# A change to a kernel

A Trainium2 kernel in raw Bass. Each change is traced through the code before it is run; then its result is given, and at the end why.

## The inputs

From the reference program:

~~~python
D_MODEL = 1024
BATCH = 1
SEQ = 256
DEPTH = 2
GRID_W = 64
RMS_EPS = 1e-6
LB_FLOOR = 1e-12
MASK_VALUE = -1e30
A_DK = 128
A_DV = A_DK
A_WIDTH = D_MODEL // 2
A_HEADS = A_WIDTH // A_DK
HGRN_CHUNK = 32
B_DH = 64
B_WIDTH = D_MODEL - A_WIDTH
B_HEADS = B_WIDTH // B_DH
NA_KR = 8
NA_KC = 16
C_CONFIGS = ((128, 1), (512, 4), (2048, 16))
C_GROUPS = len(C_CONFIGS)
C_DH = 64
C_WIDTH = D_MODEL // 2
C_HPG = C_WIDTH // C_DH
ATTN_BLOCK = 128
POOL_WINDOWS = (2, 4, 8, 16)
POOL_CH = D_MODEL - C_WIDTH
POOL_GC = POOL_CH // len(POOL_WINDOWS)
D_FF = ((8 * D_MODEL // 3 + 255) // 256) * 256
FFN_CONV = 3
EVEN_IN = 5 * A_WIDTH + 3 * B_WIDTH
ODD_IN = 3 * C_GROUPS * C_WIDTH + POOL_CH
MIX_W = D_MODEL
N_EVEN = (DEPTH + 1) // 2
N_ODD = DEPTH // 2
kernel_name = 'hybrid_hgrn2_natten_dilated_pool_encoder'
F32 = jnp.float32
_drawn_inputs = setup_inputs
def setup_inputs(seed: int = 0) -> dict:
    key = jax.random.key(seed)
    ks = jax.random.split(key, 20)
    nrm = lambda k, shape, s=1.0: s * jax.random.normal(k, shape, F32)
    return {
        'x': nrm(ks[0], (BATCH, SEQ, D_MODEL)),
        'c': nrm(ks[1], (BATCH, D_MODEL)),
        'ada_w': nrm(ks[2], (DEPTH, D_MODEL, 6 * D_MODEL), 0.5 * D_MODEL ** -0.5),
        'ada_b': nrm(ks[3], (DEPTH, 6 * D_MODEL), 0.02),
        'norm_mix_g': 1.0 + nrm(ks[4], (DEPTH, D_MODEL), 0.1),
        'norm_ffn_g': 1.0 + nrm(ks[5], (DEPTH, D_MODEL), 0.1),
        'even_w_in': nrm(ks[6], (N_EVEN, D_MODEL, EVEN_IN), D_MODEL ** -0.5),
        'even_w_out': nrm(ks[7], (N_EVEN, MIX_W, D_MODEL), MIX_W ** -0.5),
        'hgrn_lb_logits': nrm(ks[8], (N_EVEN, A_WIDTH)),
        'hgrn_norm_g': 1.0 + nrm(ks[9], (N_EVEN, A_DV), 0.1),
        'na_rpb': nrm(ks[10], (N_EVEN, B_HEADS, 2 * NA_KR - 1, 2 * NA_KC - 1), 0.1),
        'odd_w_in': nrm(ks[11], (N_ODD, D_MODEL, ODD_IN), D_MODEL ** -0.5),
        'odd_w_out': nrm(ks[12], (N_ODD, MIX_W, D_MODEL), MIX_W ** -0.5),
        'pool_w': nrm(ks[13], (N_ODD, len(POOL_WINDOWS), POOL_GC, POOL_GC), POOL_GC ** -0.5),
        'pool_scale': 1.0 + nrm(ks[14], (N_ODD, POOL_CH), 0.1),
        'ffn_w_up': nrm(ks[15], (DEPTH, D_MODEL, 2 * D_FF), D_MODEL ** -0.5),
        'ffn_conv_w': nrm(ks[16], (DEPTH, FFN_CONV, D_FF), FFN_CONV ** -0.5),
        'ffn_conv_b': nrm(ks[17], (DEPTH, D_FF), 0.02),
        'ffn_w_down': nrm(ks[18], (DEPTH, D_FF, D_MODEL), D_FF ** -0.5),
        'final_norm_g': 1.0 + nrm(ks[19], (D_MODEL,), 0.1),
    }
def setup_inputs(seed=0):
    import zlib
    import numpy as np
    out = dict(_drawn_inputs(seed))
    spreads = {}
    factors = {'hgrn_norm_g': 3.635, 'na_rpb': 8.0, 'pool_scale': 3.041, 'ffn_conv_b': 8.0}
    for name, (base, spread) in spreads.items():
        noise = np.random.default_rng([zlib.crc32(name.encode()), seed]).standard_normal(out[name].shape)
        drawn = base * np.exp(spread * noise) if base else spread * noise
        out[name] = __import__('jax').numpy.asarray(drawn.astype(out[name].dtype))
    for name, factor in factors.items():
        out[name] = (out[name] * factor).astype(out[name].dtype)
    return out
~~~

## The kernel

This version passes the check below. Parts that the changes do not touch are left out, as marked.

~~~python
from contextlib import ExitStack
from functools import partial
import numpy as np
import concourse.bass as bass
from concourse import mybir
ALU = mybir.AluOpType
ACT = mybir.ActivationFunctionType
AX_X = mybir.AxisListType.X
F32 = mybir.dt.float32
F32R = mybir.dt.float32r
I32 = mybir.dt.int32
P = 128
D = 1024
T = 256
KT = D // P
TT = T // P
# ... lines 17 to 20 left out
FT = D_FF // P
GRID_W, NA_KR, NA_KC = 64, 8, 16
NA_HEADS, DH = 8, 64
A_HEADS = 4
# ... lines 25 to 27 left out
SCALE = DH ** -0.5
# ... lines 29 to 32 left out
N_EI, N_EO, N_UP, N_DN, N_OI, N_OO = 16, 4, FT, FT // 2, 20, 4
# ... lines 34 to 41 left out
LEVELS = (1, 2, 4, 8, 16, 32, 64, 128)
GLA_STEPS = 1 + len(LEVELS)
GLA_DONE = 2 * GLA_STEPS - 1
SB = 64
SMALL = 1 + LEVELS.index(SB)
STEPS = 16
PAIRS = STEPS // 2
# ... lines 49 to 53 left out
C_NAT = C_HMEAN + P
# ... lines 55 to 58 left out
C_ALL = C_INV + 4 * T
V_C, V_ADAB = 0, 8
# ... lines 61 to 68 left out
def shape_constants():
# ... lines 70 to 75 left out
    half, b = p // 64, p % 64
# ... lines 77 to 101 left out
def encoder(nc, x, c, ada_w, ada_b, norm_mix_g, norm_ffn_g, even_w_in, even_w_out, hgrn_lb_logits, hgrn_norm_g,
            na_rpb, odd_w_in, odd_w_out, pool_w, pool_scale, ffn_w_up, ffn_conv_w, ffn_conv_b, ffn_w_down,
            final_norm_g, consts_in, out):
    with ExitStack() as ctx:
# ... lines 106 to 115 left out
        def sem(name):
            return ctx.enter_context(nc.semaphore(name))
# ... lines 118 to 125 left out
        consts = sb("consts", [P, C_ALL])
# ... lines 127 to 136 left out
        pstat = sb("pstat", [P, 4, 3, 2])
# ... lines 138 to 144 left out
        K = 1024
# ... lines 146 to 155 left out
        ze = at("ze", [P, N_EI, 512], F32, arena)
        nbias = at("nbias", [P, NA_HEADS, 6, GRID_W], F32, arena + 32 * K)
        ns = at("ns", [P, 4, T], F32, arena + 44 * K)
        npt = at("npt", [P, 2, 2, T], F32, arena + 48 * K)
        diag = at("diag", [P, A_HEADS * TT, SB], F32, arena + 20 * K)
        att = at("att", [P, A_HEADS, TT, T], F32, arena + 32 * K)
        qk = at("qk", [P, 4, A_HEADS * T], F32, arena + 52 * K)
        own_k = at("own_k", [P, A_HEADS * T], F32, h_at + 4 * K)[:]
        o_sq = at("o_sq", [P, A_HEADS * T], F32, arena + 44 * K)[:]
        o_rms = at("o_rms", [P, A_HEADS * T], F32, h_at + 8 * K)[:]
# ... lines 166 to 175 left out
        PADW = T + 16
        pu = at("pu", [P, 4, PADW], F32, arena + 52 * K)
        s2 = at("s2", [P, 4, PADW], F32, arena + 52 * K + 4352)
        s4 = at("s4", [P, 3, PADW], F32, arena + 52 * K + 2 * 4352)
        s8 = at("s8", [P, 2, PADW], F32, arena + 52 * K + 2 * 4352 + 3264)
        pmean = at("pmean", [P, 4, T], F32, arena + 52 * K)
        cs_low = at("cs_low", [P, 2, ROW], F32, arena + 66 * K)
        cs = [cs_low[:, 0, :], cs_low[:, 1, :], mod_acc[:, 3072:3072 + ROW], mod_acc[:, 3072 + ROW:3072 + 2 * ROW]]
        late_raw = at("late_raw", [P, 2, 1024], F32, arena + 52 * K)
        late_home = [ada_raw[:, 0, :], ada_raw[:, 1, :], late_raw[:, 0, :], late_raw[:, 1, :]]
        late_slot = [j % 4 if j < 12 else j % 2 for j in range(24)]
        fin = work[:, 0:KT // 2, :].rearrange("p k t -> p (k t)").rearrange("p (k f) -> p k f", f=P)
        y_tok = at("y_tok", [P, TT, D], F32, arena + 52 * K)
# ... lines 189 to 195 stand in the diff
        qT = ze[:, 0:2, :].rearrange("p u n -> p (u n)")
        fT = [ze[:, 2:4, :].rearrange("p u n -> p (u n)"), ze[:, 4:6, :].rearrange("p u n -> p (u n)")]
        tot = [ze[:, 2:6, :].rearrange("p u n -> p (u n)")]
        tot += [at(f"tot{n}", [P, 2 * A_HEADS * T >> n], F32, h_at + o)[:]
                for n, o in ((1, 0), (2, 12 * K), (3, 14 * K), (4, 15 * K), (5, 15 * K + 512), (6, 15 * K + 768))]
        gT = ze[:, 8:10, :].rearrange("p u n -> p (u n)")
        s_ident, s_const, s_x, s_rows = sem("s_ident"), sem("s_const"), sem("s_x"), sem("s_rows")
        bias_turned, bias_kept = sem("bias_turned"), sem("bias_kept")
        s_bias, s_odd, s_out = sem("s_bias"), sem("s_odd"), sem("s_out")
        first_landed = [sem(f"first_landed{k}") for k in range(KT)]
        w_landed = [sem(f"w_landed{i}") for i in range(RAW)]
        s_hi, s_lo, w_used = sem("s_hi"), sem("s_lo"), sem("w_used")
        ada_landed = [sem(f"ada_landed{i}") for i in range(2)]
        rest_landed = [sem(f"rest_landed{i}") for i in range(2)]
        late_landed = [sem(f"late_landed{i}") for i in range(4)]
        last_landed = [sem(f"last_landed{i}") for i in range(2)]
        ada_used, acc_zeroed, mod_summed, mod_ready = sem("ada_used"), sem("acc_zeroed"), sem("mod_summed"), sem("mod_ready")
        rows_turned, vecs_ready, x_turned, x_ready, cact_ready = (
            sem("rows_turned"), sem("vecs_ready"), sem("x_turned"), sem("x_ready"), sem("cact_ready"))
        gain_ready, norm_sq, norm_sum, rstd_ready, norm_mul, h_hi_ready, h_lo_ready = (
            sem("gain_ready"), sem("norm_sq"), sem("norm_sum"), sem("rstd_ready"), sem("norm_mul"), sem("h_hi_ready"),
            sem("h_lo_ready"))
        rms_ready, gla_rms, rstd_spread = sem("rms_ready"), sem("gla_rms"), sem("rstd_spread")
        sq_added, half_used, sq_summed, fin_ready = sem("sq_added"), sem("half_used"), sem("sq_summed"), sem("fin_ready")
        z_evicted, x_updated, dve_chain = sem("z_evicted"), sem("x_updated"), sem("dve_chain")
        conv_mid, conv_taps, silu_ready, hid_ready, hid_hi_ready, hid_lo_ready = (
            sem("conv_mid"), sem("conv_taps"), sem("silu_ready"), sem("hid_ready"), sem("hid_hi_ready"),
            sem("hid_lo_ready"))
        scored, shifted, exp_done, turned, probs_kept, attended, out_taken, out_turned, out_placed = (
            sem("scored"), sem("shifted"), sem("exp_done"), sem("turned"), sem("probs_kept"), sem("attended"),
            sem("out_taken"), sem("out_turned"), sem("out_placed"))
        wrapped = sem("wrapped")
        lb_diff, lb_exp, lb_ready, gate_act, gates_ready, gla_done, diag_taken, att_copied, att_ready = (
            sem("lb_diff"), sem("lb_exp"), sem("lb_ready"), sem("gate_act"), sem("gates_ready"),
            sem("gla_done"), sem("diag_taken"),
            sem("att_copied"), sem("att_ready"))
        gla_out, gla_sq, gla_mean, gla_normed = sem("gla_out"), sem("gla_sq"), sem("gla_mean"), sem("gla_normed")
        own_ready, gla_grown = sem("own_ready"), sem("gla_grown")
        down_summed, mod_gathered, mod_kept = sem("down_summed"), sem("mod_gathered"), sem("mod_kept")
        pool_step, pool_mixed, pool_taken = sem("pool_step"), sem("pool_mixed"), sem("pool_taken")
        y_turned, y_copied = sem("y_turned"), [[sem(f"y_copied{t}{half}") for half in (0, 1)] for t in range(TT)]
        def stream(eng, first, count, unroll, step):
            trips = count // unroll
            if trips > 1:
# ... lines 240 to 247 left out
        def grow(eng, first, side, n, c):
            h, half = LEVELS[n], A_HEADS * T // 2
            to = qk[:, first:first + 2, c * half:(c + 1) * half].rearrange("p a (b two h) -> p a b two h", two=2,
                                                                            h=h)[:, :, :, side, :]
            total = tot[n].rearrange("p (d q) -> p d q", d=2)[:, :, c * half // h:(c + 1) * half // h]
            total = total.rearrange("p d (b two) -> p d b two", two=2)[:, :, :, 1 - side]
            return eng.tensor_tensor(to, to, total.unsqueeze(3).to_broadcast([P, 2, half // (2 * h), h]), ALU.mult)
        def side_of(a, h, side):
            return a.rearrange("p (b two h) -> p b two h", two=2, h=h)[:, :, side, :]
        block = ctx.enter_context(nc.Block())
        @block.sync
        def _(sp):
            sp.dma_start(consts[:, :C_HMEAN], consts_in[:, :C_HMEAN]).then_inc(s_ident, 16)
# ... lines 261 to 275 left out
            def load(i, n, src, halves_of="k"):
# ... lines 277 to 279 left out
                if halves_of == "k":
                    k = src.shape[1]
                    dst = w_raw[:, slot, :].rearrange("p (k n) -> p k n", k=k)
                    for part in (slice(0, k // 2), slice(k // 2, k)):
                        sp.dma_start(dst[:, part, :], src[:, part, :]).then_inc(w_landed[slot], 16)
                else:
                    dst = w_raw[:, slot, :].rearrange("p (k h n) -> p k h n", k=KT, h=2)
                    for h in (0, 1):
                        sp.dma_start(dst[:, :, h, :], src[:, :, h, :]).then_inc(w_landed[slot], 16)
# ... lines 289 to 303 left out
            sp.dma_start(consts[:, C_HMEAN:C_DIST], consts_in[:, C_HMEAN:C_DIST]).then_inc(s_const, 16)
            rpb_rows = 2 * NA_KC - 1
            for rr in (0, 1):
                first = (NA_KR - 1 - 2 - rr) * rpb_rows + NA_KC - 1 - (GRID_W - 1)
                src = bass.AP(na_rpb.tensor, na_rpb.offset + first,
                              [[1, GRID_W], [(2 * NA_KR - 1) * rpb_rows, NA_HEADS], [1, RPB_RUN]])
                sp.dma_start(nflip[rr * GRID_W:(rr + 1) * GRID_W, :, 0:RPB_RUN], src).then_inc(s_bias, 16)
# ... lines 311 to 344 left out
            for half in (0, 1):
                for t in range(TT):
                    cols = slice(half * 512, (half + 1) * 512)
# ... lines 348 to 351 left out
        def _(pool):
            def tile_in(l, k, q, slot, i2, t2):
                pool.wait_ge(ada_used, i2 * 2 + 2 * t2 + slot - 1)
                src = ada_w[l].rearrange("(k p) n -> k p n", p=P)[bass.ds(k, 1), :, q:q + 1024]
# ... lines 356 to 367 left out
            def link(ins):
                done[0] += 1
                ins.then_inc(pool_step, 1)
                pool.wait_ge(pool_step, done[0])
# ... lines 372 to 383 left out
            for h in range(A_HEADS):
                cols = slice(h * T, (h + 1) * T)
                ins = pool.tensor_scalar(qT[:, cols], qT[:, cols], lbt[:, 5, h:h + 1], None, ALU.mult)
            link(ins)
            for d in (0, 1):
                for h in range(A_HEADS):
                    cols = slice(h * T, (h + 1) * T)
# ... lines 391 to 393 left out
            for h in range(A_HEADS):
                cols = slice(h * T, (h + 1) * T)
# ... lines 396 to 442 left out
        def _(act):
            def split_hi(i, n, parts=(0, 1)):
# ... lines 445 to 449 left out
                for half in parts:
                    part = slice(half * UNIT // 2, (half + 1) * UNIT // 2)
                    nc.scalar.activation(w_hi[:, n % SPLIT, part], w_raw[:, n % RAW, part], ACT.Copy).then_inc(s_hi, 1)
# ... lines 453 to 459 left out
            def rms(idx):
                act.wait_ge(norm_sum, idx + 1)
                if idx:
                    to, frm = rcol[:, idx, :], aux[:, 0, 0:TT]
                else:
                    to, frm = rstd[:], aux[:, 0, 0:T]
                nc.scalar.activation(to, frm, ACT.Sqrt, bias=consts[:, C_EPS:C_EPS + 1]).then_inc(rms_ready, 1)
# ... lines 467 to 474 left out
            nc.scalar.activation(vecs[:, 0:V_ALL], aux[:, 0, 0:V_ALL], ACT.Copy).then_inc(vecs_ready, 1)
            act.wait_ge(vecs_ready, 1)
            nc.scalar.activation(cact[:], vecs[:, V_C:V_C + KT], ACT.Silu).then_inc(cact_ready, 1)
            for b in range(4):
                act.wait_ge(x_turned, b + 1)
                nc.scalar.activation(xT[:, 2 * b:2 * b + 2, :].rearrange("p k t -> p (k t)"), big[:, b, :],
                                     ACT.Copy).then_inc(x_ready, 1)
# ... lines 482 to 487 left out
            def in_step(first, zbuf, scale):
                def step(i, n):
                    act.wait_ge(w_used, i * 4 + n + 1)
                    to = zbuf[:, bass.ds(i * 4 + (n - first), 1), :].rearrange("p u n -> p (u n)")
                    nc.scalar.activation(to, acc[:, (n - first) % 2, :], ACT.Copy, scale=scale).then_inc(z_evicted, 1)
# ... lines 493 to 496 left out
            stream(act, EI, 12, 4, in_step(EI, ze, 1.0))
            act.wait_ge(lb_diff, 1)
            nc.scalar.activation(lbt[:, 1, :], lbt[:, 0, :], ACT.Exp).then_inc(lb_exp, 1)
            act.wait_ge(z_evicted, 10)
            for n in range(EI + 12, EI + N_EI):
                in_step(EI, ze, 1.0)(0, n)
                d = n - EI - 12
                if d == 0:
                    act.wait_ge(bias_kept, NA_HEADS)
                if d < 2:
                    nc.scalar.activation(qk[:, 3 * d, :], fT[d], ACT.Sigmoid, scale=-1.0).then_inc(gate_act, 1)
                    act.wait_ge(gate_act, 2 * d + 1)
                    nc.scalar.activation(fT[d], fT[d], ACT.Sigmoid).then_inc(gate_act, 1)
                elif d == 2:
                    nc.scalar.activation(qT, qT, ACT.Silu).then_inc(gate_act, 1)
            def attend_even(p):
# ... lines 513 to 519 stand in the diff
                    split_hi(0, EO, (p - 4,))
                if p in (6, 7):
                    split_hi(0, EO + 1, (p - 6,))
                r = p - 1
                if 0 <= r < PAIRS:
                    act.wait_ge(turned, 2 * r + 2)
                    if r >= 2:
                        act.wait_ge(attended, 2 * r - 2)
                    nc.scalar.activation(npt[:, r % 2].rearrange("p b k -> p (b k)"), aux[:, r % 2, :], ACT.Copy).then_inc(
                        probs_kept, 2)
                r = p - 2
                if r >= 0:
# ... lines 532 to 543 stand in the diff
            flat = att[:].rearrange("p h t n -> p h (t n)")
            for row, col in ((0, SB), (0, 7 * SB), (SB, 0), (SB, 6 * SB)):
                nc.scalar.activation(flat[row:row + SB, :, col:col + SB], big[row:row + SB, :, col:col + SB], ACT.Copy)
            act.wait_ge(gla_done, GLA_DONE)
            nc.scalar.activation(flat[:, 0:2, P:T + P], aux[:, 0, :].rearrange("p (h n) -> p h n", h=2), ACT.Copy).then_inc(att_copied, 1)
            for b in (0, 1):
                act.wait_ge(gla_out, b + 1)
                nc.scalar.activation(work[:, 2 * b:2 * b + 2, :].rearrange("p k t -> p (k t)"), big[:, b, :],
                                     ACT.Copy).then_inc(gla_sq, 1)
                nc.scalar.activation(o_sq[:, b * 512:(b + 1) * 512], big[:, b, :], ACT.Square).then_inc(gla_sq, 1)
            for b in (0, 1):
                act.wait_ge(gla_mean, b + 1)
                nc.scalar.activation(o_rms[:, b * 512:(b + 1) * 512], aux[:, b, :], ACT.Sqrt,
                                     bias=consts[:, C_EPS:C_EPS + 1]).then_inc(gla_rms, 1)
            for b in (0, 1):
                act.wait_ge(gla_normed, b + 1)
                nc.scalar.activation(h_hi[:, 2 * b:2 * b + 2, :], work[:, 2 * b:2 * b + 2, :], ACT.Copy).then_inc(h_hi_ready, 1)
# ... lines 561 to 572 left out
            def ffn(l, first_up, first_down, idx):
                norm(idx, mods[:, l, 24:32])
                def up_step(i, n):
# ... lines 576 to 590 left out
                    nc.scalar.activation(hid_hi[:, bass.ds(i * 4 + u, 1), :].rearrange("p u n -> p (u n)"),
                                         hid[:, a, :], ACT.Copy).then_inc(hid_hi_ready, 1)
# ... lines 593 to 602 left out
            def dilated(s):
                base, r = STEPS, s - 2
                if 0 <= r < STEPS:
                    act.wait_ge(turned, base + r + 1)
                    if r >= 2:
                        act.wait_ge(attended, base + r - 1)
                    nc.scalar.activation(cpt[:, r % 2, :], aux[:, r % 2, 0:ROW], ACT.Copy).then_inc(probs_kept, 1)
                if s < STEPS:
                    act.wait_ge(shifted, base + s + 1)
                    nc.scalar.activation(cs[s % 4], cs[s % 4], ACT.Exp, bias=stat[:, s % 4, 1:2],
                                         accum_out=stat[:, s % 4, 2:3]).then_inc(exp_done, 1)
                if s >= 5 and s % 2:
                    j = (s - 5) // 2
                    act.wait_ge(out_turned, j + 1)
                    nc.scalar.activation(by_residue(work[:, j // 2, :])[:, 2 * (j % 2):2 * (j % 2) + 2, :],
                                         big[:, 3, 0:P].rearrange("p (r b) -> p r b", r=2), ACT.Copy).then_inc(out_placed, 1)
            def odd_step(p):
                n, u, bank = OI + p, ODD[p], acc[:, p % 2, :]
                act.wait_ge(w_used, n + 1)
                if u < 14:
                    nc.scalar.activation(zo[:, u, :], bank, ACT.Copy, scale=SCALE if u < 6 else 1.0).then_inc(z_evicted, 1)
                elif u < 18:
                    for side in (0, 1):
                        lane = slice(64 * side, 64 * side + 64)
# ... lines 627 to 653 left out
            for s in range(BESIDE_ENDS, STEPS + 4):
# ... lines 655 to 659 left out
                if s in (12, STEPS + 3):
                    half = 0 if s == 12 else 1
# ... lines 662 to 675 left out
        def _(dve):
            chained = [0]
            def link(ins):
                chained[0] += 1
                ins.then_inc(dve_chain, 1)
                dve.wait_ge(dve_chain, chained[0])
# ... lines 682 to 700 left out
            def take_mods(e, l, first, count, bank):
                dve.wait_ge(mod_summed, e + 1)
                at = 48 * l + first
                cols = slice(V_ADAB + at, V_ADAB + at + count)
# ... lines 705 to 710 left out
            def reciprocal_rms(idx):
                dve.wait_ge(rms_ready, idx + 1)
                if idx:
                    dve.reciprocal(rcol[:, idx, :], rcol[:, idx, :]).then_inc(rstd_ready, 1)
                    dve.wait_ge(rstd_spread, idx)
                else:
                    dve.reciprocal(rstd[:], rstd[:]).then_inc(rstd_ready, 1)
                    dve.wait_ge(rstd_ready, idx + 1)
            LAG = 2
            def norm(idx, shift, order=lambda a: (a, a)):
# ... lines 721 to 724 left out
                for step in range(KT + LAG):
                    if step < KT:
                        dve.scalar_tensor_tensor(out=order(work[:, step, :])[0], in0=order(xT[:, step, :])[1],
                                                 scalar=gain[:, idx, step:step + 1], in1=order(by_token)[1], op0=ALU.mult,
                                                 op1=ALU.mult).then_inc(norm_mul, 1)
# ... lines 730 to 742 left out
            for k in range(KT):
                dve.wait_ge(first_landed[k], 16)
                if k == 0:
                    dve.tensor_scalar(sums, ada_first[k], cact[:, 0:1], None, ALU.mult).then_inc(ada_used, 1)
                else:
                    dve.wait_ge(ada_used, k)
                    dve.scalar_tensor_tensor(out=sums, in0=ada_first[k], scalar=cact[:, k:k + 1], in1=sums,
                                             op0=ALU.mult, op1=ALU.add).then_inc(ada_used, 1)
# ... lines 751 to 772 left out
            def keep_bias(first, last):
                for b in range(first, last):
                    dve.wait_ge(bias_turned, b + 1)
                    mask = consts[:, C_NAT:C_NAT + GRID_W].unsqueeze(1).to_broadcast([P, 6, GRID_W])
                    dve.tensor_tensor(nbias[:, b], big[:, b % 4, 0:6 * GRID_W].rearrange("p (e c) -> p e c", c=GRID_W), mask,
                                      ALU.add).then_inc(bias_kept, 1)
# ... lines 779 to 782 left out
            keep_bias(0, 4)
            in_step(EI + 10, (12, 13))
            in_step(EI + 11, (14, 15))
            keep_bias(4, NA_HEADS)
            for n, tiles in ((12, (16, 17)), (13, (18,)), (14, (19,)), (15, ())):
                in_step(EI + n, tiles)
            dve.wait_ge(lb_exp, 1)
            link(dve.reciprocal(lbt[:, 2, :], lbt[:, 1, :]))
            link(dve.tensor_tensor(lbt[:, 3, :], lbt[:, 1, :], lbt[:, 2, :], ALU.mult))
            link(dve.tensor_tensor(lbt[:, 0, :], lbt[:, 3, :], lbt[:, 3, :], ALU.subtract))
            dve.tensor_scalar(lbt[:, 4, :], lbt[:, 0, :], LB_FLOOR, None, ALU.max)
            dve.tensor_scalar(lbt[:, 5, :], lbt[:, 0, :], -1.0, 1.0, ALU.mult, ALU.add).then_inc(lb_ready, 1)
            def mark(ins):
# ... lines 796 to 850 stand in the diff
                for t in range(TT):
                    dve.tensor_copy(att[rows, :, t, t * P + SB * q:t * P + SB * (q + 1)],
                                    diag[rows].rearrange("p (h t) q -> p h t q", t=TT)[:, :, t, :])
            dve.wait_ge(gla_done, GLA_DONE)
            dve.tensor_copy(att[:, 2:4].rearrange("p h t n -> p h (t n)")[:, :, P:T + P],
                            aux[:, 1, :].rearrange("p (h n) -> p h n", h=2)).then_inc(att_ready, 1)
            mixed_lo(MIX_AT[0] + 1, slice(4, 8))
            keep_mods(1, 24, acc[:, 1])
            take_mods(1, 0, 16, 24, acc[:, 1])
            make_gain(1, 0, 32, V_NFFN)
            def head_pair(b):
                part = slice(b * 512, (b + 1) * 512)
                o = work[:, 2 * b:2 * b + 2, :].rearrange("p k t -> p (k t)")
                dve.wait_ge(gla_rms, b + 1)
                link(dve.reciprocal(o_rms[:, part], o_rms[:, part]))
                if b:
                    mixed_lo(MIX_AT[0] + 2, slice(0, 2))
                link(dve.scalar_tensor_tensor(out=o, in0=o, scalar=vecs[:, V_HG:V_HG + 1], in1=o_rms[:, part],
                                              op0=ALU.mult, op1=ALU.mult))
                dve.wait_ge(gate_act, 6)
                dve.tensor_tensor(o, o, gT[:, part], ALU.mult).then_inc(gla_normed, 1)
            head_pair(0)
            head_pair(1)
            mixed_lo(MIX_AT[0] + 3, slice(2, 4))
            def out_projection(l, first):
                sq = squared[1 + 2 * l]
                for n in range(first, first + N_EO):
                    last = n == first + N_EO - 1
                    if n >= first + 2:
# ... lines 880 to 883 left out
                        dve.tensor_tensor(sq[:, 0:2, :], sq[:, 0:2, :], sq[:, k:k + 2, :], ALU.add).then_inc(sq_added, 1)
                    for g in (0, 1):
# ... lines 886 to 890 left out
                        dve.scalar_tensor_tensor(out=xT[:, k, :], in0=acc[:, bank, g * T:(g + 1) * T],
                                                 scalar=mods[:, l, 16 + k:17 + k], in1=xT[:, k, :], op0=ALU.mult,
                                                 op1=ALU.add).then_inc(x_updated, 1)
# ... lines 894 to 910 left out
            def ffn(l, first_up, first_down, idx):
# ... lines 912 to 915 left out
                def up_step(adding):
                    def step(i, n):
# ... lines 918 to 922 left out
                        dve.scalar_tensor_tensor(out=conv[:, a, 1:T], in0=acc[:, a, 0:T - 1], scalar=tap(0),
                                                 in1=conv[:, a, 1:T], op0=ALU.mult, op1=ALU.add).then_inc(conv_taps, 1)
                        dve.wait_ge(conv_taps, nu * 2 + 1)
                        dve.scalar_tensor_tensor(out=conv[:, a, 0:T - 1], in0=acc[:, a, 1:T], scalar=tap(2),
                                                 in1=conv[:, a, 0:T - 1], op0=ALU.mult, op1=ALU.add).then_inc(conv_taps, 1)
                        split_lo(i, n + SPLIT, (0,))
                        dve.wait_ge(silu_ready, nu + 1)
                        dve.tensor_tensor(hid[:, a, :], gated[:, a, :], acc[:, a, T:2 * T], ALU.mult).then_inc(hid_ready, 1)
# ... lines 931 to 1026 left out
        def _(pe):
# ... lines 1028 to 1035 left out
            def feature_major(n, a, h_from=None, order=range(KT), per=1, beside=()):
                steps = [(k, g) for k in order for g in (0, 1)] if h_from is not None else \
                    [(k, g) for g in (0, 1) for k in range(KT)]
                for count, (k, g) in enumerate(steps):
                    if h_from is not None and count % (2 * per) == 0:
                        pe.wait_ge(h_lo_ready, h_from + count // (2 * per) + 1)
                    cols = slice(k * 256 + g * P, k * 256 + (g + 1) * P)
# ... lines 1043 to 1048 left out
            def token_major(n, a, order=None, beside=()):
                for t in range(TT):
                    for k in range(KT):
                        cols = slice(k * 256, (k + 1) * 256)
# ... lines 1053 to 1072 left out
            def norm_sum_of(idx, first=0, last=KT):
                for k in range(first, last):
                    pe.wait_ge(norm_sq, KT * idx + k + 1)
                    ins = pe.matmul(aux[:, 0, 0:T], mean_w, squared[idx][:, k, :], start=(k == 0), stop=(k == KT - 1),
                                    skip_group_check=True)
# ... lines 1078 to 1107 left out
            def last_of(n, a):
                for g in (0, 1):
                    if g:
                        pe.wait_ge(x_updated, (KT if n < OO else 3 * KT) - 2)
                    for k in range(KT):
                        cols = slice(k * 256 + g * P, k * 256 + (g + 1) * P)
# ... lines 1114 to 1128 left out
            def mod_turn(e, count, bank):
                pe.wait_ge(mod_kept, e + 1)
                pe.transpose(bank[:, P:P + count], mod_rows[0:count, :], ident[0:count, 0:count]).then_inc(mod_summed, 1)
# ... lines 1132 to 1135 left out
            for l in (0, 1):
                at0 = V_CW + l * 3 * FT
                ins = pe.transpose(aux[:, 0, at0:at0 + 3 * FT], rows_c[:, l, :], ident[0:3 * FT, 0:3 * FT])
            ins.then_inc(rows_turned, 1)
            pe.wait_ge(s_x, 16)
            for b in range(4):
                for k in (2 * b, 2 * b + 1):
                    for t in range(TT):
                        to = (k % 2) * T + t * P
                        ins = pe.transpose(big[:, b, to:to + P], x_tok[:, t, k * P:(k + 1) * P], ident)
                ins.then_inc(x_turned, 1)
            norm_sum_of(0)
            mod_sum(0, ADA1, 16, aux[:, 1])
            mod_turn(0, 16, aux[:, 1])
            units(EI, EI, 6, feature_major, z_evicted, 0, h_from=NORM_AT[0])
            units(EI, EI + 6, 2, token_major, z_evicted, 0)
            def turn_bias(first, last):
                for b in range(first, last):
                    if b >= 4:
                        pe.wait_ge(bias_kept, b - 3)
                    run = nflip[:, b, :]
                    windows = bass.AP(run.tensor, run.offset, [run.ap[0], [2 * NA_KC - 1, 6], [1, GRID_W]])
                    pe.matmul(big[:, b % 4, 0:6 * GRID_W], consts[:, C_FLIP:C_FLIP + P], windows, start=True,
                              stop=True).then_inc(bias_turned, 1)
            units(EI, EI + 8, 2, feature_major, z_evicted, 0)
            pe.wait_ge(s_const, 16)
            pe.wait_ge(s_bias, 16 * 2)
            turn_bias(0, 4)
            units(EI, EI + 10, 2, feature_major, z_evicted, 0)
# ... lines 1165 to 1250 stand in the diff
                    mod_part(24, acc[:, 1], range(24), 0, 6)
                elif s == SMALL:
                    mod_part(24, acc[:, 1], range(24), 6, 18)
                elif s == GLA_STEPS - 1:
                    mod_part(24, acc[:, 1], range(24), 18, 24)
            pe.wait_ge(att_copied, 1)
            pe.wait_ge(att_ready, 1)
            for b in (0, 1):
                for hd in (2 * b, 2 * b + 1):
                    for t in range(TT):
                        v = ze[:, 6 + hd // 2, t * T + (hd % 2) * P:t * T + (hd % 2 + 1) * P]
                        ins = pe.matmul(big[:, b, (hd % 2) * T:(hd % 2 + 1) * T], v, att[:, hd, t, :], start=(t == 0),
                                        stop=(t == TT - 1))
                ins.then_inc(gla_out, 1)
            def head_mean(b):
                pe.wait_ge(gla_sq, 2 * b + 2)
                pe.matmul(aux[:, b, :], hmean_w, o_sq[:, b * 512:(b + 1) * 512], start=True, stop=True).then_inc(
                    gla_mean, 1)
            def part_of(n, u, ks, ready, first=False, last=False):
                split_ready(0, 2, n)
                pe.wait_ge(h_lo_ready, ready)
                for count, k in enumerate(ks):
                    for g in (0, 1):
                        cols = slice(k * 256 + g * P, k * 256 + (g + 1) * P)
                        ins = three(acc[:, u, g * T:(g + 1) * T], (w_hi[:, n % SPLIT, cols], w_lo[:, n % SPLIT, cols]),
# ... lines 1276 to 1290 left out
            def ffn(l, first_up, first_down, idx):
                norm_sum_of_sums(idx, l)
                units(first_up, first_up, N_UP, feature_major, hid_ready, l * FT, h_from=NORM_AT[idx])
                def down_unit(i, n):
# ... lines 1295 to 1300 left out
                    for kk, g in order:
                        hk = bass.ds(i * 4 + (2 * u + kk), 1)
                        hh = [a[:, hk, :].rearrange("p u n -> p (u n)") for a in (hid_hi, hid_lo)]
                        cols = slice(kk * D + g * P, kk * D + (g + 1) * P)
# ... lines 1305 to 1407 left out
            def half_of(u, ks, ready, first):
                n = OO + u
                split_ready(0, 2, n)
                for count, k in enumerate(ks):
                    if k % 2 == 0:
                        pe.wait_ge(h_lo_ready, ready[k // 2])
                    for g in (0, 1):
                        cols = slice(k * 256 + g * P, k * 256 + (g + 1) * P)
# ... lines 1416 to 1481 left out
~~~

## The check

Each version is built for the chip and then run in the instruction-level simulator with its race detector on. The run must end, and the outputs must be finite and agree with the reference within bounds. A version can fail by a data race, a semaphore race, a deadlock, NaN or inf, wrong values, a read of memory that it has not written, or a refusal by the build. The simulator fills memory that was never written with NaN and refuses most reads of bytes that still belong to an earlier tile.

## Change 1, to the kernel above

~~~diff
--- before.py
+++ after.py
@@ -189,7 +189,7 @@
         acc = ctx.enter_context(nc.psum_tensor("acc", [P, 2, 512], F32))
         big = ctx.enter_context(nc.psum_tensor("big", [P, 4, 512], F32))
         aux = ctx.enter_context(nc.psum_tensor("aux", [P, 2, 512], F32))
-        diag_banks = [aux[:, 0], aux[:, 1], acc[:, 0], acc[:, 1]]
+        diag_banks = [aux[:, 0], None, big[:, 0], big[:, 1], big[:, 2], big[:, 3], aux[:, 1]]
         ident = consts[:, C_ID:C_ID + P]
         mean_w = consts[:, C_MEAN:C_MEAN + P]
         hmean_w = consts[:, C_HMEAN:C_HMEAN + P]
@@ -513,7 +513,7 @@
                 if p < PAIRS:
                     act.wait_ge(shifted, 2 * p + 2)
                     for b in (0, 1):
-                        nc.scalar.activation(big[:, 2 * (p % 2) + b, T:2 * T], ns[:, 2 * (p % 2) + b, :], ACT.Exp,
+                        nc.scalar.activation(big[:, 2 + p % 2, b * T:(b + 1) * T], big[:, 2 + p % 2, b * T:(b + 1) * T], ACT.Exp,
                                              bias=pstat[:, p % 4, 0, b:b + 1], accum_out=pstat[:, p % 4, 1, b:b + 1]).then_inc(
                             exp_done, 1)
                 if p in (4, 5):
@@ -532,12 +532,13 @@
                     act.wait_ge(attended, 2 * r + 2)
                     nc.scalar.activation(work[:, 4 + r // 2, (r % 2) * P:(r % 2 + 1) * P], acc[:, r % 2, 0:P],
                                          ACT.Copy).then_inc(out_placed, 1)
-            for p in range(PAIRS + 2):
+            for p in range(PAIRS + 1):
                 attend_even(p)
+            act.wait_ge(gla_done, 3)
+            nc.scalar.activation(diag[:], diag_banks[0].rearrange("p (b q) -> p b q", q=SB), ACT.Copy).then_inc(diag_taken, 1)
+            attend_even(PAIRS + 1)
             nc.scalar.activation(gT, gT, ACT.Silu).then_inc(gate_act, 1)
             preload(ACT.Sqrt)
-            act.wait_ge(gla_done, 1)
-            nc.scalar.activation(diag[:], diag_banks[0].rearrange("p (b q) -> p b q", q=SB), ACT.Copy).then_inc(diag_taken, 1)
             act.wait_ge(out_placed, STEPS // 2)
             nc.scalar.activation(h_hi[:, 4:8, :], work[:, 4:8, :], ACT.Copy).then_inc(h_hi_ready, 1)
             act.wait_ge(gla_done, GLA_DONE - 2)
@@ -796,55 +797,70 @@
                 chained[0] += 1
                 ins.then_inc(dve_chain, 1)
             def attend_even(p):
-                r = p - 1
-                if r >= 0:
-                    dve.wait_ge(exp_done, 2 * r + 2)
-                    link(dve.reciprocal(pstat[:, r % 4, 2, :], pstat[:, r % 4, 1, :]))
-                    for b in (0, 1):
-                        a = 2 * (r % 2) + b
-                        dve.tensor_scalar(ns[:, a, :], big[:, a, T:2 * T], pstat[:, r % 4, 2, b:b + 1], None,
-                                          ALU.mult).then_inc(out_taken, 1)
                 if p < PAIRS:
                     a, h, e = p % 2, 2 * (p // 2), 2 - 2 * (p % 2)
                     dve.wait_ge(scored, 2 * p + 2)
-                    if p >= 2:
-                        dve.wait_ge(turned, 2 * p - 2)
                     for b in (0, 1):
-                        ins = dve.scalar_tensor_tensor(out=ns[:, 2 * a + b, :], in0=big[:, 2 * a + b, 0:T], scalar=SCALE,
+                        half = slice(b * T, (b + 1) * T)
+                        ins = dve.scalar_tensor_tensor(out=big[:, 2 + a, half], in0=big[:, a, half], scalar=SCALE,
                                                        op0=ALU.mult, op1=ALU.add,
                                                        in1=nbias[:, h + b, e:e + 4, :].rearrange("p e c -> p (e c)"))
                         if b == 0:
                             mark(ins)
                     link(ins)
-                    dve.tensor_reduce(pstat[:, p % 4, 0, :], ns[:, 2 * a:2 * a + 2, :], AX_X, ALU.max, negate=True).then_inc(
-                        shifted, 2)
+                    dve.tensor_reduce(pstat[:, p % 4, 0, :], big[:, 2 + a, :].rearrange("p (b n) -> p b n", b=2), AX_X,
+                                      ALU.max, negate=True).then_inc(shifted, 2)
+                r = p - 1
+                if r >= 0:
+                    dve.wait_ge(exp_done, 2 * r + 2)
+                    link(dve.reciprocal(pstat[:, r % 4, 2, :], pstat[:, r % 4, 1, :]))
+                    if r >= 2:
+                        dve.wait_ge(turned, 2 * r - 2)
+                    for b in (0, 1):
+                        dve.tensor_scalar(ns[:, 2 * (r % 2) + b, :], big[:, 2 + r % 2, b * T:(b + 1) * T], pstat[:, r % 4, 2, b:b + 1], None,
+                                          ALU.mult).then_inc(out_taken, 1)
+            def next_total(n):
+                pairs = tot[n].rearrange("p (b two) -> p b two", two=2)
+                link(dve.tensor_tensor(tot[n + 1], pairs[:, :, 0], pairs[:, :, 1], ALU.mult))
             def dil_shift(s):
                 h, t = 2 * (s // 4) + s % 2, s // 2 % 2
                 col = C_DIST + t * ROW
                 return dve.scalar_tensor_tensor(out=cs[s % 4], in0=consts[:, col:col + ROW], scalar=-slope(0, h),
                                                 in1=big[:, s % 2, 0:ROW], op0=ALU.mult, op1=ALU.add)
-            for p in range(PAIRS + 1):
+            for p in range(PAIRS):
                 attend_even(p)
                 if p < 4:
                     add_first(ADA1_POOL + p)
+            dve.wait_ge(own_ready, 1)
+            next_total(0)
+            attend_even(PAIRS)
             def take_diag(s):
                 dve.wait_ge(gla_done, 2 * s + 1)
-                src = diag_banks[s % 4].rearrange("p (b q) -> p b q", q=SB)
                 dve.wait_ge(diag_taken, s)
                 col = C_LVL + (s - 1) * SB
-                mask = consts[:, col:col + SB].bitcast(I32).unsqueeze(1).to_broadcast([P, A_HEADS * TT, SB])
-                dve.copy_predicated(diag[:], mask, src).then_inc(diag_taken, 1)
-            dve.wait_ge(own_ready, 1)
+                mask = consts[:, col:col + SB].bitcast(I32).unsqueeze(1)
+                blocks = A_HEADS * TT
+                if s == 1:
+                    dve.wait_ge(out_placed, PAIRS)
+                    for c in (0, 1):
+                        ins = dve.copy_predicated(diag[:, c * blocks // 2:(c + 1) * blocks // 2, :],
+                                                  mask.to_broadcast([P, blocks // 2, SB]),
+                                                  acc[:, c, P:P + T].rearrange("p (b q) -> p b q", q=SB))
+                else:
+                    ins = dve.copy_predicated(diag[:], mask.to_broadcast([P, blocks, SB]),
+                                              diag_banks[s].rearrange("p (b q) -> p b q", q=SB))
+                ins.then_inc(diag_taken, 1)
             for n in range(len(LEVELS) - 1):
-                if n < len(LEVELS) - 2:
-                    pairs = tot[n].rearrange("p (b two) -> p b two", two=2)
-                    link(dve.tensor_tensor(tot[n + 1], pairs[:, :, 0], pairs[:, :, 1], ALU.mult))
+                if 0 < n < len(LEVELS) - 2:
+                    next_total(n)
                 for c in (0, 1):
-                    dve.wait_ge(gla_done, 2 * (n + 1) + c)
+                    dve.wait_ge(gla_done, 2 * (n + 1) + c if n else 1 + c)
                     grow(dve, 2, 1, n, c)
                     grow(dve, 0, 0, n, c).then_inc(gla_grown, 1)
-                if n:
-                    take_diag(n)
+                if n == 1:
+                    take_diag(1)
+                if 1 <= n and n + 1 < SMALL:
+                    take_diag(n + 1)
             dve.wait_ge(diag_taken, SMALL)
             for q in range(P // SB):
                 rows = slice(SB * q, SB * (q + 1))
@@ -1165,86 +1181,98 @@
             turn_bias(4, NA_HEADS)
             units(EI, EI + 12, 2, feature_major, z_evicted, 0)
             units(EI, EI + 14, 2, token_major, z_evicted, 0)
-            def attend_even(p):
-                if p < PAIRS:
-                    a, h, t = p % 2, 2 * (p // 2), p % 2
-                    if p >= 2:
-                        pe.wait_ge(shifted, 2 * p - 2)
-                    cols = (h // 2 % 2) * T
+            def score_even(p):
+                a, h, t = p % 2, 2 * (p // 2), p % 2
+                if p >= 2:
+                    pe.wait_ge(shifted, 2 * p - 2)
+                cols = (h // 2 % 2) * T
+                for b in (0, 1):
+                    lane = slice(b * DH, (b + 1) * DH)
+                    ins = pe.matmul(big[:, a, b * T:(b + 1) * T], ze[lane, 10 + h // 4, cols + t * P:cols + (t + 1) * P],
+                                    ze[lane, 12 + h // 4, cols:cols + T], start=True, stop=True)
+                ins.then_inc(scored, 2)
+            def turn_even(r):
+                pe.wait_ge(out_taken, 2 * r + 2)
+                if r >= 2:
+                    pe.wait_ge(probs_kept, 2 * r - 2)
+                for b in (0, 1):
+                    for kt in range(TT):
+                        ins = pe.transpose(aux[:, r % 2, b * T + kt * P:b * T + (kt + 1) * P],
+                                           ns[:, 2 * (r % 2) + b, kt * P:(kt + 1) * P], ident)
+                ins.then_inc(turned, 2)
+            def out_even(r):
+                if r == 0:
+                    pe.wait_ge(z_evicted, N_EI)
+                if r >= 2:
+                    pe.wait_ge(out_placed, r - 1)
+                if r in (PAIRS - 4, PAIRS - 3):
+                    pe.wait_ge(own_ready, 1)
+                    pe.wait_ge(gates_ready, 1)
+                    within(1, r - PAIRS + 4).then_inc(gla_done, 1)
+                pe.wait_ge(probs_kept, 2 * r + 2)
+                h = 2 * (r // 2)
+                for kt in range(TT):
                     for b in (0, 1):
-                        lane = slice(b * DH, (b + 1) * DH)
-                        ins = pe.matmul(big[:, 2 * a + b, 0:T], ze[lane, 10 + h // 4, cols + t * P:cols + (t + 1) * P],
-                                        ze[lane, 12 + h // 4, cols:cols + T], start=True, stop=True)
-                    ins.then_inc(scored, 2)
-                r = p - 1
-                if 0 <= r < PAIRS:
-                    pe.wait_ge(out_taken, 2 * r + 2)
-                    if r >= 2:
-                        pe.wait_ge(probs_kept, 2 * r - 2)
-                    for b in (0, 1):
-                        for kt in range(TT):
-                            ins = pe.transpose(aux[:, r % 2, b * T + kt * P:b * T + (kt + 1) * P],
-                                               ns[:, 2 * (r % 2) + b, kt * P:(kt + 1) * P], ident)
-                    ins.then_inc(turned, 2)
-                r = p - 2
-                if 0 <= r < PAIRS:
-                    if r == 0:
-                        pe.wait_ge(z_evicted, N_EI)
-                    pe.wait_ge(probs_kept, 2 * r + 2)
-                    if r >= 2:
-                        pe.wait_ge(out_placed, r - 1)
-                    h = 2 * (r // 2)
-                    for kt in range(TT):
-                        for b in (0, 1):
-                            v = ze[:, 14 + h // 4, kt * T + (h % 4 + b) * DH:kt * T + (h % 4 + b + 1) * DH]
-                            ins = pe.matmul(acc[b * DH:(b + 1) * DH, r % 2, 0:P], v, npt[:, r % 2, b, kt * P:(kt + 1) * P],
-                                            start=kt == 0, stop=kt == TT - 1, skip_group_check=True)
-                    ins.then_inc(attended, 2)
-            pe.wait_ge(z_evicted, 14)
-            for p in range(PAIRS + 2):
-                attend_even(p)
+                        v = ze[:, 14 + h // 4, kt * T + (h % 4 + b) * DH:kt * T + (h % 4 + b + 1) * DH]
+                        ins = pe.matmul(acc[b * DH:(b + 1) * DH, r % 2, 0:P], v, npt[:, r % 2, b, kt * P:(kt + 1) * P],
+                                        start=kt == 0, stop=kt == TT - 1, skip_group_check=True)
+                ins.then_inc(attended, 2)
             S = A_HEADS * T
             flat = qk[:].rearrange("p a n -> p (a n)")
-            pe.wait_ge(own_ready, 1)
-            pe.wait_ge(gates_ready, 1)
-            for s in range(GLA_STEPS):
+            def within(s, c):
                 h = LEVELS[s - 1]
+                for hd in (2 * c, 2 * c + 1):
+                    for b in range(T // SB):
+                        tok = hd * T + b * SB
+                        row, col = (b % 2) * SB, (hd * TT + b // 2) * SB
+                        if s == 1:
+                            to = acc[row:row + SB, c, P + col - c * T:P + col - c * T + SB]
+                        else:
+                            to = diag_banks[s][row:row + SB, col:col + SB]
+                        if s == 0:
+                            ins = pe.matmul(to, own_k[:, tok:tok + SB], qT[:, tok:tok + SB], start=True, stop=True,
+                                            skip_group_check=True)
+                            continue
+                        for side, k, q in ((1, 0, 2), (0, 3, 1)):
+                            ins = pe.matmul(side_of(to, h, side), qk[:, k, tok:tok + SB],
+                                            side_of(qk[:, q, tok:tok + SB], h, side), start=True, stop=True,
+                                            skip_group_check=True)
+                return ins
+            def across(s, c):
+                h = LEVELS[s - 1]
+                for hd in (2 * c, 2 * c + 1):
+                    for b in range(T // (2 * h)):
+                        for d in (0, 1):
+                            left, right = 2 * h * b, 2 * h * b + h
+                            ktok, qtok = (left, right) if d == 0 else (right, left)
+                            row, t = ktok % P, ktok // P
+                            k0, q0 = (0 if d == 0 else 3) * S + hd * T + ktok, (2 if d == 0 else 1) * S + hd * T + qtok
+                            to = aux[:, c, (hd % 2) * T + d * P:(hd % 2) * T + (d + 1) * P] if h == P else \
+                                big[row:row + h, hd, t * T + qtok:t * T + qtok + h]
+                            ins = pe.matmul(to, flat[:, k0:k0 + h], flat[:, q0:q0 + h], start=True, stop=True,
+                                            skip_group_check=True)
+                return ins
+            pe.wait_ge(z_evicted, 14)
+            score_even(0)
+            for p in range(PAIRS + 1):
+                if p + 1 < PAIRS:
+                    score_even(p + 1)
+                if p >= 1:
+                    turn_even(p - 1)
+                if p == PAIRS:
+                    pe.wait_ge(probs_kept, 2 * PAIRS - 2)
+                    within(0, 0)
+                    within(0, 1).then_inc(gla_done, 1)
+                if p >= 2:
+                    out_even(p - 2)
+            out_even(PAIRS - 1)
+            for s in range(2, GLA_STEPS):
+                if s >= SMALL - 1:
+                    pe.wait_ge(probs_kept, 2 * PAIRS)
+                    pe.wait_ge(diag_taken, min(s - 1, SMALL))
                 for c in (0, 1):
-                    if s >= 2:
-                        pe.wait_ge(gla_grown, 2 * (s - 2) + c + 1)
-                    if s >= 4 and s < SMALL and c == 0:
-                        pe.wait_ge(diag_taken, s - 3)
-                    if s == 2 and c == 0:
-                        pe.wait_ge(out_placed, PAIRS)
-                    if s == SMALL + 1 and c == 0:
-                        pe.wait_ge(diag_taken, SMALL - 1)
-                    for hd in (2 * c, 2 * c + 1):
-                        if s < SMALL:
-                            for b in range(T // SB):
-                                tok = hd * T + b * SB
-                                row, col = (b % 2) * SB, (hd * TT + b // 2) * SB
-                                to = diag_banks[s % 4][row:row + SB, col:col + SB]
-                                if s == 0:
-                                    ins = pe.matmul(to, own_k[:, tok:tok + SB], qT[:, tok:tok + SB], start=True, stop=True,
-                                                    skip_group_check=True)
-                                    continue
-                                for side, k, q in ((1, 0, 2), (0, 3, 1)):
-                                    ins = pe.matmul(side_of(to, h, side), qk[:, k, tok:tok + SB],
-                                                    side_of(qk[:, q, tok:tok + SB], h, side), start=True, stop=True,
-                                                    skip_group_check=True)
-                            continue
-                        for b in range(T // (2 * h)):
-                            for d in (0, 1):
-                                left, right = 2 * h * b, 2 * h * b + h
-                                ktok, qtok = (left, right) if d == 0 else (right, left)
-                                row, t = ktok % P, ktok // P
-                                k0, q0 = (0 if d == 0 else 3) * S + hd * T + ktok, (2 if d == 0 else 1) * S + hd * T + qtok
-                                to = aux[:, c, (hd % 2) * T + d * P:(hd % 2) * T + (d + 1) * P] if h == P else \
-                                    big[row:row + h, hd, t * T + qtok:t * T + qtok + h]
-                                ins = pe.matmul(to, flat[:, k0:k0 + h], flat[:, q0:q0 + h], start=True, stop=True,
-                                                skip_group_check=True)
-                    if s or c:
-                        ins.then_inc(gla_done, 1)
+                    pe.wait_ge(gla_grown, 2 * (s - 2) + c + 1)
+                    (within if s < SMALL else across)(s, c).then_inc(gla_done, 1)
                 if s == SMALL - 1:
                     pe.wait_ge(ada_used, ADA2)
                     pe.wait_ge(diag_taken, 4)
~~~

### Trace

1. The diff, hunk by hunk.
- `diag_banks`: seven entries now, indexed by `s`: aux0, None, big0 to big3, aux1.
- ACT `attend_even`: Exp runs in place in `big[:, 2 + p % 2]` instead of from `ns` into `big`.
- ACT order: the `diag` copy moves before `attend_even(PAIRS + 1)` and waits for `gla_done` 3.
- DVE `attend_even`: scale and bias go from big0/1 into big2/3, the normalised result goes to `ns`, and the score part comes before the normalise part.
- DVE `next_total(0)`, `take_diag` and the level loop: new banks, order and counts.
- PE: `score_even`, `turn_even`, `out_even`, `within` and `across`, with new waits. Level step 1 goes to `acc[:, c, P:P+T]`, between attention outputs.

2. Constants. `LEVELS` has 8 entries, so GLA_STEPS = 9, GLA_DONE = 17, SMALL = 1 + 6 = 7 and PAIRS = 8. Increments of `gla_done`: `out_even(4)` gives 1, `out_even(5)` gives 2, `within(0, 1)` gives 3, and s = 2..8 give two each, which ends at 17. Every `GLA_DONE` wait is met, and `GLA_DONE - 2` = 15 still means that s = 7 is complete.

3. Score banks. `score_even(p)` writes `big[:, p % 2]`. For p = 2 it waits for `shifted` 2, and `shifted` rises by 2 per pair, so pair 0's read of big0 is done. For p = 7 it waits for 12, pairs 0 to 5, and pair 5 was big1's last user. The first trip overwrites banks that `turn_bias` used. `z_evicted` 14 comes after ACT's `act.wait_ge(bias_kept, NA_HEADS)`, so DVE has read all of them.

4. Banks big2/3. DVE `scalar_tensor_tensor` for p writes big[2+a], with one PSUM input, one SBUF input and fp32 output. That respects the limit of one PSUM tensor input. ACT exponentiates after `shifted` 2p+2, and DVE normalises after `exp_done` 2r+2. At p = 2, DVE has already waited for `exp_done` 2 in iteration 1, so ACT has left big2. While ACT handles pair p in bank 2+a, DVE normalises pair p-1 in the other bank. No two engines meet in one bank.

5. Does the write of pair p overtake DVE's own read for pair p-2? `tensor_scalar` (b = 0, then b = 1) of r = p-2 precedes `scalar_tensor_tensor` of p, with no wait for `out_taken`. Both run on VectorE. The Trainium skill (VectorE page) describes a strict flush: the next op does not start until the pipe has emptied. Its warning concerns a later read that sees an earlier write too early. Here a later write follows an earlier read, and every element is read before the earlier op ends. The hardware order holds; whether the detector asks for a semaphore on such a pair is not shown. This stays a small residue.

6. `ns` and `pstat`. Normalise r writes `ns[2*(r%2)+b]` after `turned` 2r-2, so pair r-2 has been transposed. At r = 7 it waits for 14, given by `turn_even(6)` at p = 7. `pstat[r % 4, 2]` was last read by pair r-4, whose transposes are older still. The sum column is rewritten by ACT Exp p after `shifted` 2p+2, by which time DVE has passed pair p-4's reciprocal. The `link` covers reciprocal to `tensor_scalar`, and `mark` plus `link` cover both halves before the reduce.

7. PE loop by hand. Before the loop: score 0. p = 0: score 1. p = 1: score 2, turn 0. p = 2: score 3, turn 1, out 0. p = 6: score 7, turn 5, out 4. p = 7: turn 6, out 5. p = 8: turn 7, wait for `probs_kept` 14, `within(0, ·)`, out 6. Then out 7. `turn_even(r)` waits for `probs_kept` 2r-2, pairs 0 to r-2, so aux[r%2] is free. `probs_kept` 14 covers pair 6, aux0's last reader, before `within(0, ·)` writes aux0.

8. `within(1, c)` in acc. At r = 4, c = 0, PE has waited for `out_placed` 3, pairs 0 to 2, so ACT has left acc0. At r = 5, c = 1, `out_placed` 4 covers pair 3 in acc1. Columns: for head 2c, `P + col - c * T` starts at 128 and the range ends at 384, clear of the output's 0:128. Later `start=True` matmuls in that bank clear written bits but not data (the Trainium skill, PSUM page), so the level 1 values survive pairs 4 to 7. Nothing accumulates onto them. All 128 rows are written, and both sides fill every 64-column block.

9. Reader of acc: `take_diag(1)` waits for `gla_done` 3 and `out_placed` 8. ACT has then finished with acc, and pair 7's placing implies that PE's last output there is complete. The halves of `diag` take blocks 0:4 and 4:8, which match 256 columns each. PE next writes acc1 in `mod_part` after `diag_taken` 4, well after this read.

10. Can the new waits form a cycle? PE at `out_even(4)` waits for `own_ready` and `gates_ready` from Pool. The printed Pool lines use gate data and `lbt`, produced before attention; the remaining Pool lines are left out. ACT reaches `act.wait_ge(gla_done, 3)` after Exp 7, probs 7 and placing 6. Placing 6 needs `attended` 14, from out 6, which PE reaches with `probs_kept` 14. Probs 7 needs `turned` 16 and `attended` 12. DVE's `attend_even(8)` needs only `exp_done` 16 and `turned` 12 then 14. `out_placed` 8 needs only out 7. No cycle appears in the printed lines.

11. Growth. `grow` n = 0 waits for `gla_done` 1 + c, so the half of `qk` that `within(1, c)` read is free, while `within(0, ·)` reads `own_k` and `qT` only. n = 1 waits for 4 and 5, the increments of s = 2. n = 6 waits for 14 and 15, those of s = 7. PE's s = 8 needs `gla_grown` 13 and 14, which n = 6 gives. `next_total(0)` runs after `own_ready` and is linked before n = 1 reads `tot[1]`. `tot[1]` covers h_at 0 to 4K and `own_k` 4K to 8K, so they do not overlap.

12. `diag_taken`: ACT gives 1 and `take_diag(s)` gives s+1. n = 1 takes 1 and 2, then n = 2..5 take 3..6, ending at 7 = SMALL. s = 2..5 write big0..3 after `gla_grown` 1, which follows DVE's last normalise, so those banks are idle. s = 6 waits for `probs_kept` 16 before aux1. s = 7 waits for `diag_taken` 6, so takes 2 to 5 have left big0..3. s = 8 waits for 7, so take 6 has left aux1, and ACT left aux0 at count 1. Each wait is met by a take that DVE reaches earlier.

13. Overlays. `diag` lies at arena + 20K, the bytes of `ze[:, 10]`. ACT writes it after `gla_done` 3, issued after `score_even(7)`; matmuls complete in program order. ACT's `h_hi[:, 4:8]` may overlay `own_k`; its last printed reader, `within(0, ·)`, is also behind `gla_done` 3. The first diag content stays ordered before the masked copies by `dve.wait_ge(diag_taken, s)`.

14. Weighing. No printed access is left unordered across engines, counts end where their consumers expect, and the bank of each level matches its reader. The riskiest new access is level 1 kept in acc beside attention outputs, closed by `dve.wait_ge(out_placed, PAIRS)` and the earlier `out_placed` waits. The residue is the same-engine overwrite in step 5 and the unseen Pool lines. The forecast is a pass.

Verdict before the run: it passes the check (chance of passing: 82 in 100).

### Result

The version failed with a data race.

~~~text
PsumBankConflict: PSUM bank conflict (core 0): PE WRITE(big) and the earlier PE WRITE(big) both use PSUM bank 2, partitions 0-31, and nothing orders them: the earlier instruction is PE instruction #822 and engine PE is only synchronized with PE instructions through #725. PSUM collision: two Tensor Engine matmuls from different row tiles (stationary operands at SBUF partitions 0 and 64, tiling mode 64x128) write the same PSUM bank quadrant (partitions 0-127 and 0-127) without ordering. The PE array runs different row tiles of one tiling mode concurrently; on trn2 this is NRT error 1004 (PSUM_COLLISION) at 4 or more fp32 columns per matmul and silently wrong sums at 1-2 columns.
Prior Instruction I-4619 :  PE Matmult wait:S[z_evicted]>=14 out=[dt.float32@big_set:[[2048, 128], [1, 256]]] in=[dt.float32@ze_86_set+6144:[[8192, 64], [1, 256]], dt.float32@ze_86_set+5120:[[8192, 64], [1, 128]]] start_tensor_calc=True stop_tensor_calc=True tile_size=(64, 128) tile_position=(0, 0) 
Current Instruction I-4620 :  PE Matmult out=[dt.float32@big_set+256:[[2048, 128], [1, 256]]] in=[dt.float32@ze_86_set+530432:[[8192, 64], [1, 256]], dt.float32@ze_86_set+529408:[[8192, 64], [1, 128]]] start_tensor_calc=True stop_tensor_calc=True tile_size=(64, 128) tile_position=(64, 0)  update:S[scored]+=2
~~~

## Trying a fix

The message names two PE matmuls, I-4619 at tile_position (0, 0) and I-4620 at (64, 0), both of tile_size (64, 128), both writing `big`: columns 0:256 and, at +256, columns 256:512 of one 2 KiB bank. They are the b = 0 and b = 1 matmuls of `score_even(0)`: `lane` starts the stationary `ze` slice at partition 0 and then 64, while both outputs cover all 128 partitions. The old code gave b its own bank, `big[:, 2 * a + b, 0:T]`; the changed output `big[:, a, b * T:(b + 1) * T]` shares one, and queue order does not separate row tiles. All eight pairs have this slip. A repair must make b = 1 wait for the completion of b = 0. Splitting the banks by b instead would put PE and DVE in one bank across neighbouring pairs; a wait keeps the new layout. The other printed attention matmuls take stationary operands over all 128 partitions.

~~~diff
--- before.py
+++ after.py
@@ -1189,7 +1189,8 @@
                 for b in (0, 1):
                     lane = slice(b * DH, (b + 1) * DH)
-                    ins = pe.matmul(big[:, a, b * T:(b + 1) * T], ze[lane, 10 + h // 4, cols + t * P:cols + (t + 1) * P],
-                                    ze[lane, 12 + h // 4, cols:cols + T], start=True, stop=True)
-                ins.then_inc(scored, 2)
+                    if b:
+                        pe.wait_ge(scored, 2 * p + 1)
+                    pe.matmul(big[:, a, b * T:(b + 1) * T], ze[lane, 10 + h // 4, cols + t * P:cols + (t + 1) * P],
+                              ze[lane, 12 + h // 4, cols:cols + T], start=True, stop=True).then_inc(scored, 1)
             def turn_even(r):
                 pe.wait_ge(out_taken, 2 * r + 2)
~~~

Each half now raises `scored` by 1, and b = 1 starts only at 2p + 1, after b = 0 has completed. DVE still waits for 2p + 2, and the total of 16 is unchanged. Reuse of a bank by pair p + 2 is ordered through `shifted`. The wait depends only on an earlier PE matmul, so it adds no cycle. The remaining risk is a second fault behind this first stop, in the left-out Pool lines or the moved level steps, which retraced clean where printed. Chance of passing: 80 in 100.

The patched version failed with a data race.

~~~text
RaceCondition: Single-core race (core 0)
WRITE(big) without proper synchronization with prior op READ(big) which is DVE instruction #103, but this WRITE is only synchronized with DVE instructions through #102.
Prior Instruction I-2358 : DVE TensorScalarPtr wait:S[dve_chain]>=8 out=[dt.float32@ns_88_set:[[1024, 128], [1, 256]]] in=[dt.float32@big_set+1024:[[2048, 128], [1, 256]], dt.float32@pstat_67_set+4:[[24, 128], [1, 1]]] op0=AluOpType.mult reverse0=False op1=AluOpType.bypass reverse1=False apply_transpose=False is_tensor_scalar_addr=False is_scalar_tensor_tensor=False is_tensor_tensor_scan=False negate_second_output=False  update:S[out_taken]++1
[cut]
~~~

### A second try, on top of the first

The first fault is gone; another that it hid now shows, the residue that step 5 of the trace left open. The message is cut before its current instruction. DVE #103, I-2358, is the b = 0 `tensor_scalar` of r = 0: it reads `big_set+1024`, `big[:, 2, 0:T]`, and raises `out_taken` to 1. The unsynchronized WRITE(big) is likely DVE's own `scalar_tensor_tensor` of p = 2, the next write of that half; the last printed DVE wait on its own work, `dve_chain` 8, reaches only the reciprocal, #102. The line `out=big[:, 2 + a, half]` set this off, since scores formerly went to `ns`. Every p from 2 to 7 has the slip. A repair that keeps the new layout must make pair p wait until pair p - 2 has been normalised. `out_taken` counts just that: 2(p - 2) + 2 = 2p - 2.

~~~diff
--- before.py
+++ after.py
@@ -801,4 +801,6 @@
                     a, h, e = p % 2, 2 * (p // 2), 2 - 2 * (p % 2)
                     dve.wait_ge(scored, 2 * p + 2)
+                    if p >= 2:
+                        dve.wait_ge(out_taken, 2 * p - 2)
                     for b in (0, 1):
                         half = slice(b * T, (b + 1) * T)
~~~

When DVE reaches pair p, exactly 2p - 2 increments of `out_taken` have been issued, all by earlier DVE instructions, so the wait cannot deadlock and both halves of the bank have been read. Bank reuse by PE at s = 4 and 5 stays behind `gla_grown`. The first writes, p = 0 and 1, follow the linked `lbt` steps. The risk left is a third fault among the level steps in `acc` or in left-out Pool lines, still unreached by the simulator. Chance of passing: 77 in 100.

The patched version passed the check.

The run confirms both waits together under the simulator; the first wait alone failed, the second was not run alone, and the patched version was not run on a chip. The patch cures both faults and keeps the new bank layout. It gives up the overlap of the two row tiles in each pair. The first try's "A repair must make b = 1 wait for the completion of b = 0" is too strict: a bank per lane would also keep the row tiles apart, given a wait that keeps PE out of a bank while DVE reads it. That try also placed the remaining risk in the left-out Pool lines or the level steps, but the second fault lay in the printed attention lines of VectorE. Naming DVE as the writer in the second try was an inference, since the message was cut; the wait put before that write removed the report.

## Why change 1 failed

The rule for the first fault stands in the message and in the Trainium skill's PSUM page: row tiles of one mode run concurrently, and two writes into one bank and quadrant collide, whatever the columns. That page reports error 1004 at four or more fp32 columns; here there are 256. A chip would be harmed too. One bank per lane protected these matmuls before the change.

The second fault has its own rule in the check: on VectorE a write must be ordered after an earlier instruction's read of the same bytes by a completion wait or an explicit drain. Whether a chip would go wrong on this pair is not shown. Before the change, the attention lines on VectorE wrote `ns`, which PE and ACT read, and the next write over the bytes that the normalise read was ACT's Exp, which waited for `shifted`.

The trace in hindsight. Step 3 says nothing false of the waits it names, but it is where the first fault was missed. It noted "`score_even(p)` writes `big[:, p % 2]`" and tested that bank only against its VectorE reader and `turn_bias`, never one matmul of the pair against the other. The printed `lane` slice, `DH` = 64 and the removed destination `2 * a + b` were there to be compared. Step 4's "No two engines meet in one bank" leaves open two instructions of one engine. Step 14 claimed order "across engines" only, and so its forecast of a pass and its choice of level 1 in `acc` as the riskiest new access were wrong.

Step 5 also overreached. The Trainium skill's VectorE page says that the DRAIN is not a data-visibility fence and that an op not held starts earlier, so "The hardware order holds" was not established. The wait on `scored` that stood there does not cover the normalise. With the first fault mended and this gap still open, the version failed; the patched version adds `dve.wait_ge(out_taken, 2 * p - 2)` and passes.

The counts in steps 2, 7, 11 and 12 recount correctly. Step 6 miscounts: at r = 7, `dve.wait_ge(turned, 2 * r - 2)` waits for 12, given by `turn_even(5)` at p = 6, not for 14, and step 10's "`turned` 12 then 14" repeats the slip. The value 12 still covers pair 5, the last user of that half of `ns`, so the conclusion about `ns` stands.

To carry over. When a change packs matmul outputs into fewer PSUM banks, check the start partition of each matmul's operands: consecutive matmuls from different row tiles of one tiling mode must not write one bank and quadrant, even in disjoint columns, unless something orders them. When it also moves an engine's output onto bytes that the same engine read earlier, look for a completion wait between the read and the write.
